# A change to a kernel

A Trainium2 kernel in raw Bass. Each change is traced through the code before it is run; then its result is given, and at the end why.

## The inputs

From the reference program:

~~~python
D_MODEL = 1024
BATCH = 1
SEQ = 512
DEPTH = 1
CHUNK = 64
Q_BLOCK = 128
D_CONV = D_MODEL // 2
CONV_WIDTH = 31
N_DIFF_HEADS = 4
DIFF_HEAD_DIM = 64
VALUE_HEAD_DIM = 2 * DIFF_HEAD_DIM
D_ATTN = N_DIFF_HEADS * VALUE_HEAD_DIM
D_IN = 2 * D_CONV + 3 * D_ATTN
REL_BUCKETS = 32
REL_MAX_DIST = 128
N_EXPERTS = 32
TOP_K = 4
D_FF = D_MODEL
SWIGLU_LIMIT = 7.0
SWIGLU_ALPHA = 1.702
MOE_BLOCK = 128
EPS = 1e-5
kernel_name = "hybrid_conv_diffattn_moe_block"
_drawn_inputs = setup_inputs
def setup_inputs(seed: int = 0) -> dict:
    key = jax.random.key(seed)
    ks = jax.random.split(key, 21)
    f32 = jnp.float32
    def nrm(k, shape, scale):
        return jax.random.normal(k, shape, f32) * scale
    return {
        "x": nrm(ks[0], (BATCH, SEQ, D_MODEL), 1.0),
        "norm_mix_g": 1.0 + nrm(ks[1], (DEPTH, D_MODEL), 0.02),
        "w_in": nrm(ks[2], (DEPTH, D_MODEL, D_IN), D_MODEL ** -0.5),
        "conv_w": nrm(ks[3], (DEPTH, CONV_WIDTH, D_CONV), CONV_WIDTH ** -0.5),
        "conv_b": nrm(ks[4], (DEPTH, D_CONV), 0.01),
        "conv_ln_g": 1.0 + nrm(ks[5], (DEPTH, D_CONV), 0.02),
        "conv_ln_b": nrm(ks[6], (DEPTH, D_CONV), 0.01),
        "q_norm_g": 1.0 + nrm(ks[7], (DEPTH, 2, DIFF_HEAD_DIM), 0.02),
        "k_norm_g": 1.0 + nrm(ks[8], (DEPTH, 2, DIFF_HEAD_DIM), 0.02),
        "lambda_qk": nrm(ks[9], (DEPTH, 4, DIFF_HEAD_DIM), 0.1),
        "subln_g": 1.0 + nrm(ks[10], (DEPTH, VALUE_HEAD_DIM), 0.02),
        "rel_bias": nrm(ks[11], (REL_BUCKETS, N_DIFF_HEADS), 0.5),
        "w_out": nrm(ks[12], (DEPTH, D_CONV + D_ATTN, D_MODEL), (D_CONV + D_ATTN) ** -0.5),
        "norm_ffn_g": 1.0 + nrm(ks[13], (DEPTH, D_MODEL), 0.02),
        "router_w": nrm(ks[14], (DEPTH, D_MODEL, N_EXPERTS), D_MODEL ** -0.5),
        "router_b": nrm(ks[15], (DEPTH, N_EXPERTS), 0.01),
        "w_gate_up": nrm(ks[16], (DEPTH, N_EXPERTS, D_MODEL, 2 * D_FF), D_MODEL ** -0.5),
        "b_gate_up": nrm(ks[17], (DEPTH, N_EXPERTS, 2 * D_FF), 0.01),
        "w_down": nrm(ks[18], (DEPTH, N_EXPERTS, D_FF, D_MODEL), D_FF ** -0.5),
        "b_down": nrm(ks[19], (DEPTH, N_EXPERTS, D_MODEL), 0.01),
    }
def setup_inputs(seed=0):
    import zlib
    import numpy as np
    out = dict(_drawn_inputs(seed))
    spreads = {}
    factors = {'conv_b': 3.393, 'conv_ln_b': 3.882, 'router_b': 3.047, 'b_gate_up': 8.0, 'b_down': 8.0}
    for name, (base, spread) in spreads.items():
        noise = np.random.default_rng([zlib.crc32(name.encode()), seed]).standard_normal(out[name].shape)
        drawn = base * np.exp(spread * noise) if base else spread * noise
        out[name] = __import__('jax').numpy.asarray(drawn.astype(out[name].dtype))
    for name, factor in factors.items():
        out[name] = (out[name] * factor).astype(out[name].dtype)
    return out
~~~

## The kernel

This version passes the check below. Parts that the changes do not touch are left out, as marked.

~~~python
import math
from contextlib import ExitStack
import concourse.bass as bass
from concourse import mybir
F32 = mybir.dt.float32
F32R = mybir.dt.float32r
I32 = mybir.dt.int32
U32 = mybir.dt.uint32
ALU = mybir.AluOpType
ACT = mybir.ActivationFunctionType
AX = mybir.AxisListType
P = 128
S, D = 512, 1024
T, KT = S // P, D // P
DC = 512
TAPS = 31
H, DH, DV = 4, 64, 128
BUCKETS, CHUNK = 32, 64
E, TOPK, FF = 32, 4, 1024
LIMIT, ALPHA = 7.0, 1.702
EPS = 1e-5
LAMBDA_INIT = 0.8 - 0.6 * math.exp(-0.3 * 0)
SCALE = DH ** -0.5
MASKED = -1e30
EXTRA = S * TOPK // P
ITEMS = E + EXTRA
PLACES = ITEMS + 4
NOWHERE = 1 << 20
REL = S + P
CW = 2048
RING, FRONT_RING, HI = 12, 6, 3
# ... lines 32 to 37 stand in the diff
    exact = half // 2
    table = np.zeros((BUCKETS, REL), np.float32)
    for i in range(REL - 1):
        rel = i - (S - 1)
# ... lines 42 to 50 left out
def build(nc, x, norm_mix_g, w_in, conv_w, conv_b, conv_ln_g, conv_ln_b, q_norm_g, k_norm_g,
# ... lines 52 to 54 left out
    with ctx:
        base = (nc.sbuf_base + 63) // 64 * 64
        def at(name, shape, dt, offset):
            return nc.alloc_sbuf_tensor_at(name, shape, dt, offset=base + offset)
        def sem(name):
            return ctx.enter_context(nc.semaphore(name))
        ring = at("ring", [P, RING, CW], F32, 0)
# ... lines 62 to 67 stand in the diff
        inv_dc = at("inv_dc", [P, P], F32, c0 + 1536)
        ones = at("ones", [P, P], F32, c0 + 2048)
        expert_of = at("expert_of", [P, P], F32, c0 + 2560)
        sel_up = at("sel_up", [P, P], F32R, c0 + 3072)
# ... lines 72 to 75 left out
        cw_sb = at("cw_sb", [P, 4, TAPS], F32, c0 + 5504)
# ... lines 77 to 80 left out
        qg, kg, sg = vecs[:, 20:21], vecs[:, 21:22], vecs[:, 22:23]
        eps, spare = vecs[:, 23:24], vecs[:, 29:30]
        lam2, rlam = vecs[:, 24:26], vecs[:, 26:28]
        stat = at("stat", [P, 48], F32, c0 + 6176)
        ss1, rstd1 = stat[:, 0:4], stat[:, 4:8]
        ss2, rstd2 = stat[:, 8:12], stat[:, 12:16]
        so, rstdo = stat[:, 16:32], stat[:, 32:48]
# ... lines 88 to 95 left out
        bias_hi = at("bias_hi", [P, H, S], F32R, up)
        bias_lo = at("bias_lo", [P, H, S], F32R, up + 8192)
        xs = at("xs", [P, T, D], F32, up + 16384)
        qT = at("qT", [P, H, S], F32, up + 16384)
        kT = at("kT", [P, H, S], F32, up + 24576)
        v_tok = at("v_tok", [P, T, DC], F32, up + 32768)
        pd = at("pd", [P, 2, S], F32, up + 40960)
        pdT = at("pdT", [P, 2, S], F32, up + 45056)
        rows_st = at("rows_st", [P, H, REL], F32, up + 32768)
        oneh = at("oneh", [BUCKETS, REL], F32, up + 43008)
        tab_b = at("tab_b", [BUCKETS, H, P], F32, up + 45568)
        tab = at("tab", [BUCKETS, H], F32, up + 47616)
        lqk = at("lqk", [P, 4, DH], F32, up + 47648)
        h1 = at("h1", [P, T, D], F32, r0)
        uT_hi = at("uT_hi", [P, KT, S], F32R, r0 + 16384)
        uT_lo = at("uT_lo", [P, KT, S], F32R, r0 + 32768)
        PAD = TAPS - 1
        u_pad = at("u_pad", [P, 4, S + PAD], F32, r0 + 49152)
        std = at("std", [P, S], F32, r0 + 49152)
        q_tok = at("q_tok", [P, T, DC], F32, r0 + 57856)
        sig_g = at("sig_g", [P, 4, S], F32, r0 + 57856)
        o_tok = at("o_tok", [P, T, DC], F32, r0 + 57856)
        acc = at("acc", [P, 4, S], F32, r0 + 66048)
        k_tok = at("k_tok", [P, T, DC], F32, r0 + 74240)
        bias_raw = at("bias_raw", [P, H, S], F32, r0 + 74240)
        prob = at("prob", [P, 2, 2, S], F32, r0 + 74240)
        ln_tmp = at("ln_tmp", [P, 4, S], F32, r0 + 24576)
        no_token = at("no_token", [P, P, 2], I32, r0 + 66048)
        junk = at("junk", [P, S], F32, r0 + 40960)
        cw_raw = at("cw_raw", [TAPS, DC], F32, r0 + 58880)
        lprod = at("lprod", [P, 2, DH], F32, r0 + 57856)
# ... lines 127 to 132 stand in the diff
        k0 = r0 + 78336
        lg = at("lg", [P, T, E], F32, k0)
        onehj = at("onehj", [P, 2, TOPK, E], F32, c0 + 3072)
# ... lines 136 to 160 left out
        psum = ctx.enter_context(nc.psum_tensor("psum", [P, 8 * 512], F32))
        def bank(i, n=1):
            return psum[:, i * 512:(i + n) * 512]
# ... lines 164 to 166 left out
        x_loaded = [sem(f"x_loaded{t}") for t in range(T)]
        slot_loaded = [sem(f"slot_loaded{s}") for s in range(RING)]
        tab_loaded, gmix_loaded, small_loaded = sem("tab_loaded"), sem("gmix_loaded"), sem("small_loaded")
        g_ffn_loaded, braw_loaded = sem("g_ffn_loaded"), sem("braw_loaded")
# ... lines 171 to 185 stand in the diff
            sem("scores_done"), sem("max_ready"), sem("exp_done"), sem("pd_ready"))
        pdT_done, pdT_evac, pv_done, o_evac, o_std, o_scaled = (
            sem("pdT_done"), sem("pdT_evac"), sem("pv_done"), sem("o_evac"), sem("o_std"), sem("o_scaled"))
# ... lines 189 to 211 left out
        aT_done, aT_hi_done, aT_ready, y_ready = (
            sem("aT_done"), sem("aT_hi_done"), sem("aT_ready"), sem("y_ready"))
        gd_ready, gdT_done, gdT_evac, bias_dn_done, bias_dn_added, bhl_pad = (
            sem("gd_ready"), sem("gdT_done"), sem("gdT_evac"), sem("bias_dn_done"), sem("bias_dn_added"),
            sem("bhl_pad"))
# ... lines 217 to 230 stand in the diff
            return (body + number // PER_ITEM + FRONT_USES[slot(number)] + 1) * 16
        def chunk(body, number):
            return body * PER_ITEM + number + N_FRONT
# ... lines 234 to 236 left out
        consts_total, small_total = [0], [0]
        block = ctx.enter_context(nc.Block())
        @block.sync
        def _(sp):
            for t in range(T):
                sp.dma_start(h1[:, t, :], x[t * P:(t + 1) * P, :]).then_inc(x_loaded[t], 16)
            for c in range(N_FRONT):
                if c == FRONT_RING:
                    sp.wait_ge(brow_evac, 2 * H)
                    sp.dma_start(bias_rows.rearrange("h (p c) -> p h c", p=P), rows_st[:, :, :]).then_inc(bias_stored, 16)
                    sp.wait_ge(bias_stored, 16)
# ... lines 248 to 262 stand in the diff
            def load_down(number, expert, j):
                src = w_down[expert, j * 2 * P:(j + 1) * 2 * P, :].rearrange("(k p) n -> p k n", p=P)
                sp.dma_start(ring[:, slot(number), :].rearrange("p (k n) -> p k n", k=2),
                             src).then_inc(slot_loaded[slot(number)], 16)
            sp.wait_ge(pv_done, len(units))
            for m in range(2 * UP + DOWN):
                if m == PER_ITEM - 3:
                    sp.wait_ge(hn_stored, 16 * T)
                if m == PER_ITEM - 1:
                    sp.wait_ge(xg_loaded, 16)
# ... lines 273 to 279 stand in the diff
                else:
                    load_down(m, 0, m - 2 * UP)
            sp.wait_ge(items_ready, 1)
            last = sp.value_load(last_item_i[0:1, 0:1], min_val=E - 1, max_val=ITEMS - 1)
# ... lines 284 to 304 left out
        def _(pool):
            n = 0
            def const(ins):
                nonlocal n
                n += 1
                ins.then_inc(consts, 1)
                pool.wait_ge(consts, n)
            const(nc.gpsimd.memset(ident[:, :], 0.0))
            const(nc.gpsimd.memset(tri[:, :], 1.0))
            const(nc.gpsimd.affine_select(out=ident[:, :], in_=ident[:, :], compare_op=ALU.not_equal,
# ... lines 315 to 321 stand in the diff
            const(nc.gpsimd.memset(no_token[:, :, 0:1], NOWHERE))
            const(nc.gpsimd.memset(no_token[:, :, 1:2], 0))
            for b in range(3):
                const(nc.gpsimd.memset(thr[b * E:(b + 1) * E], float(P * (b + 1))))
# ... lines 326 to 440 left out
        def _(act):
            act.dma_start(tab[:, :], rel_bias).then_inc(tab_loaded, 16)
# ... lines 443 to 463 stand in the diff
                act.wait_ge(xT_done, k + 1)
                nc.scalar.activation(uT_hi[:, k, :], bank(k), ACT.Copy, scale=gmix[:, k:k + 1]).then_inc(uhi_done, 1)
# ... lines 466 to 491 stand in the diff
                    act.wait_ge(qk_evac, (which * T + t) * (2 * H + 1) + 1)
                    for m in range(2 * H):
                        nc.scalar.activation(bank(first_bank + t)[:, m * DH:(m + 1) * DH], bank(first_bank + t)[:, m * DH:(m + 1) * DH],
                                             ACT.Square, accum_out=qk_ss[:, which, t * 8 + m:t * 8 + m + 1]).then_inc(qk_evac, 1)
                act.wait_ge(qk_evac, (which + 1) * T * (2 * H + 1))
                nc.scalar.activation(qk_rstd[:, which, :], qk_ss[:, which, :], ACT.Sqrt, bias=eps,
                                     scale=1.0 / DH).then_inc(qk_std, 1)
# ... lines 499 to 513 stand in the diff
                nk = (qb + 1) * P
                act.wait_ge(max_ready, i + 1)
                if i >= 2:
# ... lines 517 to 531 stand in the diff
            def deviation():
                act.wait_ge(var_done, 1)
                nc.scalar.activation(std[:, :], bank(7), ACT.Sqrt, bias=eps).then_inc(std_done, 1)
            def silu():
                act.wait_ge(normed, 1)
                for c in range(4):
                    nc.scalar.activation(ln_tmp[:, c, :], acc[:, c, :], ACT.Silu, bias=ln_b[:, c:c + 1],
# ... lines 539 to 565 stand in the diff
            act.dma_start(g_ffn[:, :], norm_ffn_g.partition_broadcast(P)).then_inc(g_ffn_loaded, 16)
            for t in range(T):
# ... lines 568 to 678 left out
        def _(dve):
            steps = 0
            def link(ins):
                nonlocal steps
                steps += 1
                ins.then_inc(dve_step, 1)
                dve.wait_ge(dve_step, steps)
            TT = nc.vector.tensor_tensor
# ... lines 687 to 702 stand in the diff
                dve.wait_ge(uhi_done, k + 1)
                STT(out=uT_lo[:, k, :], in0=bank(k), scalar=gmix[:, k:k + 1], in1=uT_hi[:, k, :].bitcast(F32),
                    op0=ALU.mult, op1=ALU.subtract).then_inc(u_ready, 1)
            lo_front(1)
            dve.wait_ge(small_loaded, 16 * small_total[0])
# ... lines 708 to 734 stand in the diff
                    else:
                        dve.wait_ge(conv_dve, dve_taps.index((c, w - 1)) + 1)
                        STT(out=acc[:, c, :], in0=u_pad[:, c, w:w + S], scalar=cw_sb[:, c, w:w + 1],
                            in1=acc[:, c, :], op0=ALU.mult, op1=ALU.add).then_inc(conv_dve, 1)
                    tap += 1
            def qk_scale(which, tok):
                dve.wait_ge(qk_std, which + 1)
                link(nc.vector.reciprocal(qk_rstd[:, which, :], qk_rstd[:, which, :]))
# ... lines 743 to 790 stand in the diff
            def norm():
# ... lines 792 to 795 left out
            def conv_lo():
                dve.wait_ge(conv_hi, 1)
                TT(uT_lo[:, 0:4, :], ln_tmp[:, :, :], uT_hi[:, 0:4, :].bitcast(F32), ALU.subtract).then_inc(mix_conv, 1)
            def add_tile(j):
# ... lines 800 to 802 left out
                else:
# ... lines 804 to 810 stand in the diff
                    row_max(i + 1)
# ... lines 812 to 818 stand in the diff
                add_tile(j)
            dve.wait_ge(o_std, 1)
            link(nc.vector.reciprocal(rstdo[:, :], rstdo[:, :]))
# ... lines 822 to 826 left out
            for t in range(T):
                cols = slice(t * P, (t + 1) * P)
# ... lines 829 to 1000 left out
        def _(pe):
            MM = nc.tensor.matmul
            def split_mm(o, s_hi, s_lo, m_hi, m_lo, first, last):
                MM(o, s_hi, m_hi, start=first, stop=False)
# ... lines 1005 to 1021 stand in the diff
                for h in range(H):
                    if which == 1:
                        pe.wait_ge(qT_evac, h + 1)
                    for t in range(T):
# ... lines 1026 to 1066 stand in the diff
                if i >= 2:
                    pe.wait_ge(exp_done, 2 * (i - 1))
# ... lines 1069 to 1075 left out
            pe.wait_ge(kT_evac, H)
            pe.wait_ge(v_evac, T)
# ... lines 1078 to 1085 stand in the diff
                pe.wait_ge(squared, 1)
                for c in range(4):
                    ins = MM(bank(7), inv_dc[:, :], ln_tmp[:, c, :], start=(c == 0), stop=(c == 3))
# ... lines 1089 to 1095 stand in the diff
                                   first=(kk == 0), last=(kk == 3))
                if done is not None:
                    ins.then_inc(done, 1)
            def tile_of_conv(j):
                if j == 0:
                    pe.wait_ge(mix_conv, 1)
                else:
                    pe.wait_ge(h1_conv, j)
# ... lines 1104 to 1121 stand in the diff
                ins.then_inc(pv_done, 1)
            for i in range(len(units)):
# ... lines 1124 to 1129 stand in the diff
                    tile_of_conv(i - FIRST_TILE)
                pe.wait_ge(pd_ready, i + 1)
                if i >= 2:
                    pe.wait_ge(pdT_evac, i - 1)
                for kb in range(qb + 1):
                    ins = nc.tensor.transpose(bank(4 + i % 2)[:, kb * P:(kb + 1) * P], pd[:, i % 2, kb * P:(kb + 1) * P], ident[:, :])
                ins.then_inc(pdT_done, 1)
                if i >= 1:
                    values(i - 1)
            values(len(units) - 1)
            for j in range(len(units) - FIRST_TILE, 2 * T - 1):
# ... lines 1141 to 1320 left out
~~~

## The check

Each version is built for the chip and then run in the instruction-level simulator with its race detector on. The run must end, and the outputs must be finite and agree with the reference within bounds. A version can fail by a data race, a semaphore race, a deadlock, NaN or inf, wrong values, a read of memory that it has not written, or a refusal by the build. The simulator fills memory that was never written with NaN and refuses most reads of bytes that still belong to an earlier tile.

## Change 1, to the kernel above

~~~diff
--- before.py
+++ after.py
@@ -32,6 +32,7 @@
 N_FRONT = 14
 PER_ITEM = 12
 UP, DOWN = 8, 4
+PE_TAPS = CW // P
 def bucket_onehot():
     import numpy as np
     half = BUCKETS // 2
@@ -62,6 +63,7 @@
         wlo = at("wlo", [P, RING, CW], F32R, 0)
         whi = at("whi", [P, HI, CW], F32R, RING * CW * 4)
         c0 = (RING + HI) * CW * 4
+        diag = at("diag", [P, PE_TAPS, P], F32, 5 * CW * 4)
         ident = at("ident", [P, P], F32, c0)
         ident_r = at("ident_r", [P, P], F32R, c0 + 512)
         tri = at("tri", [P, P], F32, c0 + 1024)
@@ -127,6 +129,7 @@
         qk_ss = at("qk_ss", [P, 2, 32], F32, c0 + 3072)
         qk_rstd = at("qk_rstd", [P, 2, 32], F32, c0 + 3328)
         att = at("att", [P, 2, 8], F32, c0 + 3584)
+        inv_sum = at("inv_sum", [P, T * H], F32, c0 + 3648)
         hn = at("hn", [P, T, D], F32, r0 + 49152)
         hnT = at("hnT", [P, 2, KT * P], F32, r0 + 66048)
         g_ffn = at("g_ffn", [P, D], F32, r0 + 74240)
@@ -171,15 +174,18 @@
         bias_stored, bias_loaded = sem("bias_stored"), sem("bias_loaded")
         table_filled, hn_stored = sem("table_filled"), sem("hn_stored")
         consts, cast_step, dve_step, act_step = sem("consts"), sem("cast_step"), sem("dve_step"), sem("act_step")
-        ss1_done, xs_done, xT_done, uhi_done, u_ready = (
-            sem("ss1_done"), sem("xs_done"), sem("xT_done"), sem("uhi_done"), sem("u_ready"))
+        eps_set, xs_done, xT_done, uhi_done, u_ready = (
+            sem("eps_set"), sem("xs_done"), sem("xT_done"), sem("uhi_done"), sem("u_ready"))
         tab_ready, brow_done, brow_evac, bias_masked, bhi_done, bias_split = (
             sem("tab_ready"), sem("brow_done"), sem("brow_evac"), sem("bias_masked"), sem("bhi_done"),
             sem("bias_split"))
         lam_sum, lam_exp = sem("lam_sum"), sem("lam_exp")
         hi_ready, lo_ready, chunk_used = sem("hi_ready"), sem("lo_ready"), sem("chunk_used")
-        a_evac, g_sig, conv_in, conv_dve = sem("a_evac"), sem("g_sig"), sem("conv_in"), sem("conv_dve")
+        g_sig, conv_in, conv_dve = sem("g_sig"), sem("conv_in"), sem("conv_dve")
         cw_turned, cw_ready = sem("cw_turned"), sem("cw_ready")
+        diag_ready, conv_pe, conv_sum = sem("diag_ready"), sem("conv_pe"), sem("conv_sum")
+        table_set, rstd1_root, rstd1_ready, qg_scaled, inv_ready = (
+            sem("table_set"), sem("rstd1_root"), sem("rstd1_ready"), sem("qg_scaled"), sem("inv_ready"))
         qk_evac, v_evac, qk_std, qk_scaled = sem("qk_evac"), sem("v_evac"), sem("qk_std"), sem("qk_scaled")
         qkT_done, qT_evac, kT_evac = sem("qkT_done"), sem("qT_evac"), sem("kT_evac")
         scores_done, max_ready, exp_done, pd_ready = (
@@ -217,14 +223,20 @@
         pool_passed = sem("pool_passed")
         out_stored = sem("out_stored")
         W_OUT = [(0, 0), (1, 0), (0, 1), (1, 1)]
-        dve_taps = [(c, w) for pair in ((2, 0), (3, 1)) for w in range(TAPS) for c in pair]
+        ROW_BANK, U_BANK = (3, 4, 6, 7), (0, 1, 4, 5)
+        FIRST_PE_TAP = TAPS - PE_TAPS
+        dve_taps = [(c, w) for w in range(TAPS) for c in (0, 1)]
+        dve_taps += [(2, 0), (3, 0)] + [(c, w) for w in range(1, FIRST_PE_TAP) for c in (2, 3)]
+        dve_taps += [(2, w) for w in range(FIRST_PE_TAP, TAPS)]
         DVE_TAPS = len(dve_taps)
-        MEAN, CENTRE, SQUARE, VARIANCE, DEVIATION, NORM, SILU, SPLIT, FIRST_TILE = 5, 6, 6, 7, 7, 8, 9, 10, 11
-        TAPS_BESIDE = 6
+        MEAN, CENTRE, SQUARE, VARIANCE, DEVIATION, NORM, SILU, SPLIT, FIRST_TILE = 6, 6, 6, 7, 7, 8, 8, 9, 10
+        TAPS_BESIDE = 5
+        PE_TAPS_BESIDE = (0, 4, 4, 4, 4)
         HI13 = FIRST_TILE + T
         LOGITS, RANKS = (2, 4, 5, 6), (3, 7, 2, 4)
         units = [(qb, h) for qb in range(T) for h in range(H)]
-        FRONT_USES = [sum(c % FRONT_RING == s for c in range(N_FRONT)) for s in range(RING)]
+        FRONT_SLOT = [0, 1, 2, 3, 4, 5, 0, 1, 2, 3, 4, 0, 1, 2]
+        FRONT_USES = [FRONT_SLOT.count(s) for s in range(RING)]
         def slot(number):
             return (number + FRONT_RING) % RING
         def loads(body, number):
@@ -248,15 +260,18 @@
                     sp.dma_start(bias_raw[:, :, :], bias_rows[:, P - 1:P - 1 + P * (REL - 1)]
                                  .rearrange("h (p c) -> p h c", c=REL - 1)[:, :, 0:S]).then_inc(bias_loaded, 16)
                 if c >= FRONT_RING:
-                    sp.wait_ge(chunk_used, c - FRONT_RING + 1)
-                if c < 10:
+                    sp.wait_ge(chunk_used, max(b for b in range(c) if FRONT_SLOT[b] == FRONT_SLOT[c]) + 1)
+                if c < 4:
+                    first = (c % 2) * DC + (c // 2) * 256
+                    src, parts = w_in[:, first:first + 256], KT
+                elif c < 10:
                     g, kh = c // 2, c % 2
-                    src = w_in[kh * 512:(kh + 1) * 512, g * DC:(g + 1) * DC]
+                    src, parts = w_in[kh * 512:(kh + 1) * 512, g * DC:(g + 1) * DC], 4
                 else:
                     n, kh = W_OUT[c - 10]
-                    src = w_out[kh * 512:(kh + 1) * 512, n * 512:(n + 1) * 512]
-                sp.dma_start(ring[:, c % FRONT_RING, :].rearrange("p (k n) -> p k n", k=4),
-                             src.rearrange("(k p) n -> p k n", p=P)).then_inc(slot_loaded[c % FRONT_RING], 16)
+                    src, parts = w_out[kh * 512:(kh + 1) * 512, n * 512:(n + 1) * 512], 4
+                sp.dma_start(ring[:, FRONT_SLOT[c], :].rearrange("p (k n) -> p k n", k=parts),
+                             src.rearrange("(k p) n -> p k n", p=P)).then_inc(slot_loaded[FRONT_SLOT[c]], 16)
             def load_up(number, expert, k):
                 sp.dma_start(ring[:, slot(number), :], w_gate_up[expert, k * P:(k + 1) * P, :]
                              ).then_inc(slot_loaded[slot(number)], 16)
@@ -273,7 +288,7 @@
                 if m >= PER_ITEM:
                     sp.wait_ge(chunk_used, chunk(0, m) - PER_ITEM + 1)
                 elif m >= FRONT_RING:
-                    last = max(c for c in range(N_FRONT) if c % FRONT_RING == slot(m))
+                    last = max(c for c in range(N_FRONT) if FRONT_SLOT[c] == slot(m))
                     sp.wait_ge(chunk_used, last + 1)
                 if m < 2 * UP:
                     load_up(m, m // UP, m % UP)
@@ -315,7 +330,6 @@
                                           fill=1.0, base=0, pattern=[[-1, P]], channel_multiplier=1))
             const(nc.gpsimd.affine_select(out=tri[:, :], in_=tri[:, :], compare_op=ALU.is_gt,
                                           fill=0.0, base=0, pattern=[[1, P]], channel_multiplier=-1))
-            const(nc.gpsimd.memset(eps, EPS))
             const(nc.gpsimd.memset(u_pad[:, :, 0:PAD], 0.0))
             const(nc.gpsimd.memset(inv_dc[:, :], 1.0 / DC))
             const(nc.gpsimd.memset(ones[:, :], 1.0))
@@ -443,21 +457,20 @@
             act.dma_start(oneh[:, :], onehot).then_inc(tab_loaded, 16)
             with nc.allow_non_contiguous_dma(reason="a vector of 4 KB, once"):
                 act.dma_start(gmix, norm_mix_g.rearrange("(k p) -> p k", p=P)).then_inc(gmix_loaded, 16)
-            act.wait_ge(consts, consts_total[0])
+            act.wait_ge(table_set, 1)
+            nc.scalar.activation(spare, spare, ACT.Sqrt).then_inc(table_set, 1)
             for t in range(T):
                 act.wait_ge(x_loaded[t], 16)
                 nc.scalar.activation(xs[:, t, :], h1[:, t, :], ACT.Square, accum_out=ss1[:, t:t + 1]).then_inc(act_step, 1)
-            act.wait_ge(act_step, T)
-            nc.scalar.activation(rstd1[:, :], ss1[:, :], ACT.Sqrt, bias=eps, scale=1.0 / D).then_inc(ss1_done, 1)
-            for h in range(H):
-                act.wait_ge(brow_done, h + 1)
-                nc.scalar.activation(rows_st[:, h, 0:512], bank(h), ACT.Copy).then_inc(brow_evac, 1)
-                nc.scalar.activation(rows_st[:, h, 512:REL], bank(4 + h)[:, 0:REL - 512], ACT.Copy).then_inc(brow_evac, 1)
+                act.wait_ge(act_step, t + 1)
+                if t == 0:
+                    act.wait_ge(eps_set, 1)
+                nc.scalar.activation(rstd1[:, t:t + 1], ss1[:, t:t + 1], ACT.Sqrt, bias=eps, scale=1.0 / D).then_inc(rstd1_root, 1)
             def hi_front(c):
-                act.wait_ge(slot_loaded[c % FRONT_RING], 16 * (c // FRONT_RING + 1))
+                act.wait_ge(slot_loaded[FRONT_SLOT[c]], 16 * FRONT_SLOT[:c + 1].count(FRONT_SLOT[c]))
                 if c >= HI:
                     act.wait_ge(chunk_used, c - HI + 1)
-                nc.scalar.activation(whi[:, c % HI, :], ring[:, c % FRONT_RING, :], ACT.Copy).then_inc(hi_ready, 1)
+                nc.scalar.activation(whi[:, c % HI, :], ring[:, FRONT_SLOT[c], :], ACT.Copy).then_inc(hi_ready, 1)
             hi_front(0)
             act.wait_ge(gmix_loaded, 16)
             for k in range(KT):
@@ -466,26 +479,36 @@
             hi_front(1)
             hi_front(2)
             nc.scalar.activation(ident_r[:, :], ident[:, :], ACT.Copy).then_inc(cast_step, 1)
-            act.wait_ge(bias_masked, 1)
-            nc.scalar.activation(bias_hi[:, :, :], bias_raw[:, :, :], ACT.Copy).then_inc(bhi_done, 1)
+            for h in range(H):
+                act.wait_ge(brow_done, h + 1)
+                nc.scalar.activation(rows_st[:, h, 0:512], bank(ROW_BANK[h]), ACT.Copy).then_inc(brow_evac, 1)
+                nc.scalar.activation(rows_st[:, h, 512:REL], bank(5)[:, h * P:(h + 1) * P], ACT.Copy).then_inc(brow_evac, 1)
             hi_front(3)
+            def diagonals():
+                act.wait_ge(cw_ready, 1)
+                act.wait_ge(chunk_used, 6)
+                for n in range(PE_TAPS):
+                    w = FIRST_PE_TAP + n
+                    nc.scalar.activation(diag[:, n, :], ident[:, :], ACT.Copy,
+                                         scale=cw_sb[:, 3, w:w + 1]).then_inc(diag_ready, 1)
             act.wait_ge(chunk_used, 2)
-            for c in range(4):
-                nc.scalar.activation(u_pad[:, c, PAD:PAD + S], bank(c), ACT.Copy).then_inc(a_evac, 1)
+            act.wait_ge(lam_sum, 1)
+            for c in range(2):
+                nc.scalar.activation(sig_g[:, c, :], bank(2 + c), ACT.Sigmoid).then_inc(g_sig, 1)
             hi_front(4)
             hi_front(5)
             act.wait_ge(chunk_used, 4)
-            act.wait_ge(cw_turned, 1)
-            act.wait_ge(lam_sum, 1)
-            for c in range(4):
-                nc.scalar.activation(sig_g[:, c, :], bank(4 + c), ACT.Sigmoid).then_inc(g_sig, 1)
+            for c in range(2):
+                nc.scalar.activation(sig_g[:, 2 + c, :], bank(6 + c), ACT.Sigmoid).then_inc(g_sig, 1)
             hi_front(6)
+            act.wait_ge(bias_masked, 1)
+            nc.scalar.activation(bias_hi[:, :, :], bias_raw[:, :, :], ACT.Copy).then_inc(bhi_done, 1)
             hi_front(7)
             def qk_out(which, tok, first_bank, used):
                 act.wait_ge(chunk_used, used)
                 for t in range(T):
                     if which == 0 and t == 0:
-                        act.wait_ge(conv_in, 1)
+                        act.wait_ge(conv_in, 4)
                     if which == 1 and t == 0:
                         act.wait_ge(bias_split, 1)
                     nc.scalar.activation(tok[:, t, :], bank(first_bank + t), ACT.Copy).then_inc(qk_evac, 1)
@@ -499,15 +522,19 @@
             hi_front(8)
             qk_out(0, q_tok, 0, 6)
             hi_front(9)
-            hi_front(10)
             qk_out(1, k_tok, 4, 8)
-            hi_front(11)
+            diagonals()
+            act.wait_ge(qg_scaled, 1)
             for h in range(H):
                 act.wait_ge(qkT_done, h + 1)
                 nc.scalar.activation(qT[:, h, :], bank(4 + h), ACT.Copy, scale=qg).then_inc(qT_evac, 1)
             act.wait_ge(chunk_used, 10)
             for t in range(T):
                 nc.scalar.activation(v_tok[:, t, :], bank(t), ACT.Copy).then_inc(v_evac, 1)
+            for h in range(H):
+                act.wait_ge(qkT_done, H + h + 1)
+                nc.scalar.activation(kT[:, h, :], bank(4 + h), ACT.Copy, scale=kg).then_inc(kT_evac, 1)
+            act.wait_ge(lam_sum, 1)
             nc.scalar.activation(lam2[:, :], lam2[:, :], ACT.Exp).then_inc(lam_exp, 1)
             def exps(i):
                 qb, h = units[i]
@@ -517,15 +544,17 @@
                     act.wait_ge(pd_ready, i - 1)
                 for m in range(2):
                     nc.scalar.activation(prob[:, i % 2, m, 0:nk], bank(2 * (i % 2) + m)[:, 0:nk], ACT.Exp,
-                                         bias=att[:, i % 2, 2 + m:3 + m], scale=SCALE,
+                                         bias=att[:, i % 2, 2 + m:3 + m],
                                          accum_out=att[:, i % 2, 4 + m:5 + m]).then_inc(exp_done, 1)
-            def o_out(qb):
-                act.wait_ge(pv_done, H * (qb + 1))
-                nc.scalar.activation(o_tok[:, qb, :], bank(6), ACT.Copy).then_inc(o_evac, 1)
-                act.wait_ge(o_evac, qb * (H + 1) + 1)
-                for h in range(H):
-                    nc.scalar.activation(junk[:, h * DV:(h + 1) * DV], o_tok[:, qb, h * DV:(h + 1) * DV],
-                                         ACT.Square, accum_out=so[:, qb * H + h:qb * H + h + 1]).then_inc(o_evac, 1)
+            def o_out(i):
+                qb, h = units[i]
+                cols = slice(h * DV, (h + 1) * DV)
+                act.wait_ge(pv_done, i + 1)
+                act.wait_ge(inv_ready, i + 1)
+                nc.scalar.activation(o_tok[:, qb, cols], bank(6)[:, cols], ACT.Copy,
+                                     scale=inv_sum[:, i:i + 1]).then_inc(o_evac, 1)
+                nc.scalar.activation(junk[:, cols], bank(6)[:, cols], ACT.Square, scale=inv_sum[:, i:i + 1],
+                                     accum_out=so[:, i:i + 1]).then_inc(o_evac, 1)
             def square_centred():
                 act.wait_ge(centred, 1)
                 nc.scalar.activation(ln_tmp[:, :, :], acc[:, :, :], ACT.Square).then_inc(squared, 1)
@@ -539,27 +568,26 @@
                                          scale=ln_g[:, c:c + 1]).then_inc(silu_done, 1)
                 act.wait_ge(silu_done, 4)
                 nc.scalar.activation(uT_hi[:, 0:4, :], ln_tmp[:, :, :], ACT.Copy).then_inc(conv_hi, 1)
-            beside = {SQUARE: square_centred, DEVIATION: deviation, SILU: silu, HI13: lambda: hi_front(13)}
+            beside = {0: lambda: hi_front(10), 1: lambda: hi_front(11), 2: lambda: hi_front(12),
+                      SQUARE: square_centred, DEVIATION: deviation, SILU: silu, HI13: lambda: hi_front(13)}
             exps(0)
             for i in range(len(units)):
                 qb, h = units[i]
                 if i + 1 < len(units):
                     exps(i + 1)
-                if i == 1:
-                    hi_front(12)
                 act.wait_ge(pdT_done, i + 1)
                 if i >= 2:
                     act.wait_ge(pv_done, i - 1)
                 nc.scalar.activation(pdT[:, i % 2, 0:(qb + 1) * P], bank(4 + i % 2)[:, 0:(qb + 1) * P],
                                      ACT.Copy).then_inc(pdT_evac, 1)
-                if h == 0 and qb > 0:
-                    o_out(qb - 1)
+                if i > 0:
+                    o_out(i - 1)
                 if i in beside:
                     beside[i]()
             if len(units) <= HI13:
                 hi_front(13)
-            o_out(T - 1)
-            act.wait_ge(o_evac, T * (H + 1))
+            o_out(len(units) - 1)
+            act.wait_ge(o_evac, 2 * len(units))
             nc.scalar.activation(rstdo[:, :], so[:, :], ACT.Sqrt, bias=eps, scale=1.0 / DV).then_inc(o_std, 1)
             act.wait_ge(mix_conv, 1)
             act.wait_ge(pd_ready, len(units))
@@ -687,16 +715,18 @@
             TS = nc.vector.tensor_scalar
             STT = nc.vector.scalar_tensor_tensor
             COPY = nc.vector.tensor_copy
+            nc.vector.memset(spare, 1.0).then_inc(table_set, 1)
+            nc.vector.memset(eps, EPS).then_inc(eps_set, 1)
+            for t in range(T):
+                dve.wait_ge(rstd1_root, t + 1)
+                link(nc.vector.reciprocal(rstd1[:, t:t + 1], rstd1[:, t:t + 1]))
+                TS(xs[:, t, :], h1[:, t, :], rstd1[:, t:t + 1], None, ALU.mult).then_inc(xs_done, 1)
             dve.wait_ge(tab_loaded, 32)
             for h in range(H):
-                TS(tab_b[:, h, :], tab[:, h:h + 1].to_broadcast([BUCKETS, P]), 1.0 / SCALE, None, ALU.mult).then_inc(tab_ready, 1)
-            dve.wait_ge(ss1_done, 1)
-            link(nc.vector.reciprocal(rstd1[:, :], rstd1[:, :]))
-            for t in range(T):
-                TS(xs[:, t, :], h1[:, t, :], rstd1[:, t:t + 1], None, ALU.mult).then_inc(xs_done, 1)
+                COPY(tab_b[:, h, :], tab[:, h:h + 1].to_broadcast([BUCKETS, P])).then_inc(tab_ready, 1)
             def lo_front(c):
                 dve.wait_ge(hi_ready, c + 1)
-                TT(wlo[:, c % FRONT_RING, :], ring[:, c % FRONT_RING, :], whi[:, c % HI, :].bitcast(F32),
+                TT(wlo[:, FRONT_SLOT[c], :], ring[:, FRONT_SLOT[c], :], whi[:, c % HI, :].bitcast(F32),
                    ALU.subtract).then_inc(lo_ready, 1)
             lo_front(0)
             for k in range(KT):
@@ -708,27 +738,26 @@
             lq = lqk[:, :, :].rearrange("p (a b) d -> p a b d", b=2)
             link(TT(lprod[:, :, :], lq[:, :, 0, :], lq[:, :, 1, :], ALU.mult))
             nc.vector.tensor_reduce(out=lam2[:, :], in_=lprod[:, :, :], axis=AX.X, op=ALU.add).then_inc(lam_sum, 1)
+            lo_front(2)
             dve.wait_ge(cw_turned, 1)
-            COPY(cw_sb[:, :, :], bank(4)[:, 0:4 * 32].rearrange("p (c w) -> p c w", c=4)[:, :, 0:TAPS]).then_inc(cw_ready, 1)
-            dve.wait_ge(bias_loaded, 16)
-            nc.vector.memset(bias_raw[0:CHUNK, :, S - CHUNK:S], MASKED / SCALE).then_inc(bias_masked, 1)
-            lo_front(2)
-            dve.wait_ge(bhi_done, 1)
-            TT(bias_lo[:, :, :], bias_raw[:, :, :], bias_hi[:, :, :].bitcast(F32), ALU.subtract).then_inc(bias_split, 1)
+            COPY(cw_sb[:, :, :], bank(2)[:, 0:4 * 32].rearrange("p (c w) -> p c w", c=4)[:, :, 0:TAPS]).then_inc(cw_ready, 1)
+            TS(qg, qg, SCALE, None, ALU.mult).then_inc(qg_scaled, 1)
             lo_front(3)
-            lo_front(4)
-            lo_front(5)
-            dve.wait_ge(g_sig, 4)
-            dve.wait_ge(a_evac, 4)
-            TT(u_pad[:, :, PAD:], u_pad[:, :, PAD:], sig_g[:, :, :], ALU.mult).then_inc(conv_in, 1)
+            def gated(c):
+                dve.wait_ge(g_sig, c + 1)
+                TT(u_pad[:, c, PAD:], bank(U_BANK[c]), sig_g[:, c, :], ALU.mult).then_inc(conv_in, 1)
+            def split_bias():
+                dve.wait_ge(bhi_done, 1)
+                TT(bias_lo[:, :, :], bias_raw[:, :, :], bias_hi[:, :, :].bitcast(F32), ALU.subtract).then_inc(bias_split, 1)
             tap = 0
             def conv(count):
                 nonlocal tap
                 for c, w in dve_taps[tap:tap + count]:
                     if tap == 0:
-                        dve.wait_ge(conv_in, 1)
                         dve.wait_ge(cw_ready, 1)
                         dve.wait_ge(table_filled, 16)
+                    if w == 0:
+                        dve.wait_ge(conv_in, c + 1)
                     if w == 0:
                         TS(acc[:, c, :], u_pad[:, c, 0:S], cw_sb[:, c, 0:1], cb[:, c:c + 1], ALU.mult,
                            ALU.add).then_inc(conv_dve, 1)
@@ -743,48 +772,56 @@
                 v = tok[:, :, :].rearrange("p t (m d) -> p (t m) d", d=DH)
                 TT(v, v, qk_rstd[:, which, :].unsqueeze(2).to_broadcast([P, T * 2 * H, DH]),
                    ALU.mult).then_inc(qk_scaled, 1)
+            gated(0)
+            gated(1)
+            conv(4)
+            lo_front(4)
+            conv(18)
+            dve.wait_ge(bias_loaded, 16)
+            nc.vector.memset(bias_raw[0:CHUNK, :, S - CHUNK:S], MASKED).then_inc(bias_masked, 1)
+            gated(2)
+            gated(3)
+            lo_front(5)
+            conv(6)
             lo_front(6)
-            conv(20)
+            conv(10)
+            split_bias()
             lo_front(7)
             conv(20)
             lo_front(8)
-            conv(18)
+            conv(6)
             qk_scale(0, q_tok)
             lo_front(9)
-            conv(18)
-            lo_front(10)
-            conv(16)
+            conv(12)
             qk_scale(1, k_tok)
-            lo_front(11)
-            for h in range(H):
-                dve.wait_ge(qkT_done, H + h + 1)
-                TS(kT[:, h, :], bank(4 + h), kg, None, ALU.mult).then_inc(kT_evac, 1)
+            conv(2)
             dve.wait_ge(lam_exp, 1)
-            link(nc.vector.memset(rlam[:, 0:1], 1.0))
             link(TT(rlam[:, 1:2], lam2[:, 1:2], lam2[:, 0:1], ALU.subtract))
             link(TS(rlam[:, 1:2], rlam[:, 1:2], LAMBDA_INIT, None, ALU.subtract))
             def row_max(i):
                 qb, h = units[i]
                 nk = (qb + 1) * P
                 dve.wait_ge(scores_done, i + 1)
-                link(nc.vector.tensor_reduce(
-                    out=att[:, i % 2, 0:2],
+                nc.vector.tensor_reduce(
+                    out=att[:, i % 2, 2:4],
                     in_=bank(2 * (i % 2), 2).rearrange("p (m k) -> p m k", m=2)[:, :, 0:nk],
-                    axis=AX.X, op=ALU.max))
-                TS(att[:, i % 2, 2:4], att[:, i % 2, 0:2], -SCALE, None, ALU.mult).then_inc(max_ready, 1)
+                    axis=AX.X, op=ALU.max, negate=True).then_inc(max_ready, 1)
             def difference(i):
                 qb, h = units[i]
                 nk = (qb + 1) * P
                 dve.wait_ge(exp_done, 2 * i + 2)
-                link(nc.vector.reciprocal(att[:, i % 2, 6:8], att[:, i % 2, 4:6]))
-                link(TT(att[:, i % 2, 6:8], att[:, i % 2, 6:8], rlam[:, :], ALU.mult))
+                link(nc.vector.reciprocal(att[:, i % 2, 6:7], att[:, i % 2, 5:6]))
+                link(TS(att[:, i % 2, 7:8], att[:, i % 2, 4:5], att[:, i % 2, 6:7], rlam[:, 1:2], ALU.mult, ALU.mult))
                 if i == 0:
                     dve.wait_ge(bias_stored, 16)
                 if i >= 2:
                     dve.wait_ge(pdT_done, i - 1)
-                link(TS(pd[:, i % 2, 0:nk], prob[:, i % 2, 1, 0:nk], att[:, i % 2, 7:8], None, ALU.mult))
-                STT(out=pd[:, i % 2, 0:nk], in0=prob[:, i % 2, 0, 0:nk], scalar=att[:, i % 2, 6:7],
-                    in1=pd[:, i % 2, 0:nk], op0=ALU.mult, op1=ALU.add).then_inc(pd_ready, 1)
+                STT(out=pd[:, i % 2, 0:nk], in0=prob[:, i % 2, 1, 0:nk], scalar=att[:, i % 2, 7:8],
+                    in1=prob[:, i % 2, 0, 0:nk], op0=ALU.mult, op1=ALU.add).then_inc(pd_ready, 1)
+                nc.vector.reciprocal(inv_sum[:, i:i + 1], att[:, i % 2, 4:5]).then_inc(inv_ready, 1)
+            def add_pe_taps():
+                dve.wait_ge(conv_pe, 1)
+                TT(acc[:, 3, :], bank(7), acc[:, 3, :], ALU.add).then_inc(conv_sum, 1)
             def centre():
                 dve.wait_ge(mean_done, 1)
                 TT(acc[:, :, :], acc[:, :, :], bank(7).unsqueeze(1).to_broadcast([P, 4, S]), ALU.subtract).then_inc(centred, 1)
@@ -804,7 +841,11 @@
                     dve.wait_ge(chunk_used, 10 + n + 1)
                 cols = slice(n * 512, (n + 1) * 512)
                 TT(h1[:, t, cols], bank(7), h1[:, t, cols], ALU.add).then_inc(h1_conv, 1)
-            beside = {CENTRE: centre, NORM: norm, SPLIT: conv_lo, 13: lambda: lo_front(12)}
+            def conv_end():
+                conv(DVE_TAPS)
+                add_pe_taps()
+            beside = {MEAN - 1: conv_end, CENTRE: centre, CENTRE + 1: lambda: lo_front(10), NORM: norm, SPLIT: conv_lo,
+                      SPLIT + 1: lambda: lo_front(11), 13: lambda: lo_front(12)}
             row_max(0)
             for i in range(len(units)):
                 if i + 1 < len(units):
@@ -812,7 +853,8 @@
                 if i > FIRST_TILE:
                     add_tile(i - FIRST_TILE - 1)
                 difference(i)
-                conv(TAPS_BESIDE if i < MEAN else DVE_TAPS)
+                if i < MEAN - 1:
+                    conv(TAPS_BESIDE)
                 if i in beside:
                     beside[i]()
             for j in range(len(units) - FIRST_TILE - 1, 2 * T - 2):
@@ -1005,17 +1047,15 @@
                 MM(o, s_lo, m_hi, start=False, stop=False)
                 return MM(o, s_hi, m_lo, start=False, stop=last)
             pe.wait_ge(consts, consts_total[0])
-            pe.wait_ge(tab_ready, H)
-            for h in range(H):
-                MM(bank(h), tab_b[:, h, :], oneh[:, 0:512], start=True, stop=True)
-                MM(bank(4 + h)[:, 0:REL - 512], tab_b[:, h, :], oneh[:, 512:REL], start=True, stop=True).then_inc(brow_done, 1)
-            for k in range(KT):
-                if k == 0:
-                    pe.wait_ge(brow_evac, 2 * H)
-                    pe.wait_ge(xs_done, T)
-                for t in range(T):
+            for t in range(T):
+                pe.wait_ge(xs_done, t + 1)
+                for k in range(KT):
                     ins = nc.tensor.transpose(bank(k)[:, t * P:(t + 1) * P], xs[:, t, k * P:(k + 1) * P], ident[:, :])
-                ins.then_inc(xT_done, 1)
+                    if t == T - 1:
+                        ins.then_inc(xT_done, 1)
+            def bias_row(h):
+                MM(bank(ROW_BANK[h]), tab_b[:, h, :], oneh[:, 0:512], start=True, stop=True)
+                MM(bank(5)[:, h * P:(h + 1) * P], tab_b[:, h, :], oneh[:, 512:REL], start=True, stop=True).then_inc(brow_done, 1)
             def turn_qk(which, tok):
                 pe.wait_ge(qk_scaled, which + 1)
                 pe.wait_ge(qk_evac, 2 * T * (2 * H + 1))
@@ -1026,41 +1066,64 @@
                         ins = nc.tensor.transpose(bank(4 + h)[:, t * P:(t + 1) * P],
                                                   tok[:, t, h * 2 * DH:(h + 1) * 2 * DH], ident[:, :])
                     ins.then_inc(qkT_done, 1)
-            for c in range(10):
+            for c in range(4):
+                pe.wait_ge(lo_ready, c + 1)
+                if c == 1:
+                    pe.wait_ge(cw_ready, 1)
+                if c == 2:
+                    pe.wait_ge(brow_evac, 2 * H)
+                W_hi, W_lo = whi[:, c % HI, :], wlo[:, FRONT_SLOT[c], :]
+                for o in range(2):
+                    if c == 1 and o == 1:
+                        pe.wait_ge(brow_evac, 2)
+                    for k in range(KT):
+                        if c == 0 and o == 0:
+                            pe.wait_ge(u_ready, k + 1)
+                        wc = slice(k * 256 + o * P, k * 256 + (o + 1) * P)
+                        ins = split_mm(bank(2 * c + o), W_hi[:, wc], W_lo[:, wc], uT_hi[:, k, :], uT_lo[:, k, :],
+                                       first=(k == 0), last=(k == KT - 1))
+                ins.then_inc(chunk_used, 1)
+                if c == 0:
+                    pe.wait_ge(small_loaded, 16 * small_total[0])
+                    for o in range(4):
+                        ins = nc.tensor.transpose(bank(2)[:, o * 32:o * 32 + TAPS], cw_raw[:, o * P:(o + 1) * P],
+                                                  ident[0:TAPS, 0:TAPS])
+                    ins.then_inc(cw_turned, 1)
+                    pe.wait_ge(tab_ready, H)
+                    for h in range(H):
+                        bias_row(h)
+            for c in range(4, 10):
                 g, kh, first_bank = c // 2, c % 2, 4 * (c // 2 % 2)
                 pe.wait_ge(lo_ready, c + 1)
-                if c < 2:
-                    pe.wait_ge(u_ready, 4 + 4 * c)
-                if c == 2:
-                    pe.wait_ge(cw_ready, 1)
                 if c == 4:
-                    pe.wait_ge(a_evac, 4)
+                    pe.wait_ge(conv_in, 2)
                 if c == 6:
-                    pe.wait_ge(g_sig, 4)
+                    pe.wait_ge(conv_in, 4)
                 if c == 8:
                     pe.wait_ge(qk_evac, T * (2 * H + 1))
-                W_hi, W_lo = whi[:, c % HI, :], wlo[:, c % FRONT_RING, :]
+                W_hi, W_lo = whi[:, c % HI, :], wlo[:, FRONT_SLOT[c], :]
                 for o in range(4):
                     for kk in range(4):
                         k, cols = 4 * kh + kk, slice(o * P, (o + 1) * P)
                         wk = slice(kk * 512, (kk + 1) * 512)
-                        ends = dict(first=(k == 0), last=(k == KT - 1))
-                        if g < 2:
-                            wc = slice(kk * 512 + o * P, kk * 512 + (o + 1) * P)
-                            ins = split_mm(bank(first_bank + o), W_hi[:, wc], W_lo[:, wc], uT_hi[:, k, :], uT_lo[:, k, :], **ends)
-                        else:
-                            ins = split_mm(bank(first_bank + o), uT_hi[:, k, cols], uT_lo[:, k, cols], W_hi[:, wk], W_lo[:, wk], **ends)
+                        ins = split_mm(bank(first_bank + o), uT_hi[:, k, cols], uT_lo[:, k, cols], W_hi[:, wk], W_lo[:, wk],
+                                       first=(k == 0), last=(k == KT - 1))
                     if c == 9 and o == 2:
                         turn_qk(0, q_tok)
                 ins.then_inc(chunk_used, 1)
-                if c == 0:
-                    pe.wait_ge(u_ready, KT)
-                    pe.wait_ge(small_loaded, 16 * small_total[0])
-                    for o in range(4):
-                        ins = nc.tensor.transpose(bank(4)[:, o * 32:o * 32 + TAPS], cw_raw[:, o * P:(o + 1) * P],
-                                                  ident[0:TAPS, 0:TAPS])
-                    ins.then_inc(cw_turned, 1)
             turn_qk(1, k_tok)
+            tap = 0
+            def conv_taps(count):
+                nonlocal tap
+                for n in range(tap, tap + count):
+                    w = FIRST_PE_TAP + n
+                    if n == 0:
+                        pe.wait_ge(conv_in, 4)
+                    pe.wait_ge(diag_ready, n + 1)
+                    ins = MM(bank(7), diag[:, n, :], u_pad[:, 3, w:w + S], start=(n == 0), stop=(n == PE_TAPS - 1))
+                tap += count
+                if count and tap == PE_TAPS:
+                    ins.then_inc(conv_pe, 1)
             def scores(i):
                 qb, h = units[i]
                 nk = (qb + 1) * P
@@ -1078,8 +1141,11 @@
             pe.wait_ge(bias_split, 1)
             pe.wait_ge(cast_step, 1)
             def mean_part(c):
-                pe.wait_ge(conv_dve, dve_taps.index((c, TAPS - 1)) + 1)
-                ins = MM(bank(7), inv_dc[:, :], acc[:, c, :], start=(c == 2), stop=(c == 1))
+                if c == 3:
+                    pe.wait_ge(conv_sum, 1)
+                else:
+                    pe.wait_ge(conv_dve, dve_taps.index((c, TAPS - 1)) + 1)
+                ins = MM(bank(7), inv_dc[:, :], acc[:, c, :], start=(c == 3), stop=(c == 1))
                 if c == 1:
                     ins.then_inc(mean_done, 1)
             def variance():
@@ -1089,7 +1155,7 @@
                 ins.then_inc(var_done, 1)
             def half_rows(o, c, t, done):
                 n, kh = W_OUT[c - 10]
-                W_hi, W_lo = whi[:, c % HI, :], wlo[:, c % FRONT_RING, :]
+                W_hi, W_lo = whi[:, c % HI, :], wlo[:, FRONT_SLOT[c], :]
                 for kk in range(4):
                     k, cols, wk = 4 * kh + kk, slice(t * P, (t + 1) * P), slice(kk * 512, (kk + 1) * 512)
                     ins = split_mm(o, uT_hi[:, k, cols], uT_lo[:, k, cols], W_hi[:, wk], W_lo[:, wk],
@@ -1104,18 +1170,17 @@
                 c = 10 + j // T
                 pe.wait_ge(lo_ready, c + 1)
                 half_rows(bank(7), c, j % T, tile_done if j % T < T - 1 else chunk_used)
-            def last_means():
-                mean_part(3)
-                mean_part(1)
-            beside = {MEAN - 2: lambda: mean_part(2), MEAN - 1: lambda: mean_part(0), MEAN: last_means,
-                      VARIANCE: variance}
+            def means():
+                for c in (3, 2, 0, 1):
+                    mean_part(c)
+            beside = {MEAN: means, VARIANCE: variance}
             scores(0)
             scores(1)
             def values(i):
                 qb, h = units[i]
                 pe.wait_ge(pdT_evac, i + 1)
                 if h == 0 and qb >= 1:
-                    pe.wait_ge(o_evac, (qb - 1) * (H + 1) + 1)
+                    pe.wait_ge(o_evac, 2 * H * qb)
                 for kb in range(qb + 1):
                     ins = MM(bank(6)[:, h * DV:(h + 1) * DV], pdT[:, i % 2, kb * P:(kb + 1) * P],
                              v_tok[:, kb, h * DV:(h + 1) * DV], start=(kb == 0), stop=(kb == qb))
@@ -1124,6 +1189,8 @@
                 qb, h = units[i]
                 if i + 2 < len(units):
                     scores(i + 2)
+                if i < len(PE_TAPS_BESIDE):
+                    conv_taps(PE_TAPS_BESIDE[i])
                 if i in beside:
                     beside[i]()
                 if FIRST_TILE <= i < FIRST_TILE + 2 * T:
~~~

### Trace

1. Hunks in order.
- PE_TAPS = 2048/128 = 16; `diag` [P,16,P] F32 at byte 40960; `inv_sum` at c0+3648.
- Semaphores `eps_set`, `table_set`, `rstd1_root`, `rstd1_ready`, `qg_scaled`, `inv_ready`, `diag_ready`, `conv_pe` and `conv_sum` come; `ss1_done` and `a_evac` go. New bank maps, tap list, step numbers and FRONT_SLOT.
- SP: chunks 0 to 3 become 1024x256 pieces; slots follow FRONT_SLOT.
- Pool: the eps memset goes.
- ACT: per-tile root, later row evacuation, diagonals, kT, per-unit `o_out`.
- DVE: eps, spare, `gated`, conv counts, negated max, unnormalised `pd`, `inv_sum`, `add_pe_taps`.
- PE: transposes by t, bias rows after chunk 0, conv taps in bank 7, means in one place.

2. Slots. FRONT_SLOT is 0,1,2,3,4,5,0,1,2,3,4,0,1,2. Waits before reloading: c=6 needs chunk_used 1, c=10 needs 5, c=11 needs 7 (b=6), c=13 needs 9 (b=8). Each is the previous user plus one. ACT's load target for c=12 is 16*3=48, the third load of slot 1. Uses are 3,3,3,2,2,1, total 14. Item load m=6 maps to slot 0 and waits 12; m=8 maps to slot 2 and waits 14. These counts agree.

3. Does `diag` overwrite live weights? It is 16*128*4=8192 bytes, exactly slot 5, whose only front user is c=5. ACT waits `chunk_used, 6`. The next load of slot 5 is m=11, which waits chunk_used 6, but SP first waits `pv_done, len(units)`. Those matmuls follow every tap on PE, where matmuls complete in order. Closed.

4. Start. DVE sets spare and eps; ACT waits table_set 1, then raises it to 2 itself, so only DVE's increment can meet the wait. eps_set precedes the first root. ACT lost its consts wait, yet its first use of `ident` follows xT_done, and PE waited consts. `small_loaded` reaches ACT's kg through qg_scaled. The gmix wait stays.

5. Early banks. Transposes fill banks 0-7. Chunk 0 writes bank 0 after u_ready 1 and has waited u_ready 8 by k=7, before bank 1. The cw transpose (bank 2) and rows (3,4,6,7,5) follow. Chunk 1: bank 2 after cw_ready, bank 3 after brow_evac 2. Chunk 2 (4,5) and chunk 3 (6,7) follow brow_evac 8. a columns land in 0,1,4,5, gates in 2,3,6,7; U_BANK and the sigmoids match. Chunk 4 needs conv_in 2, chunk 6 needs conv_in 4; each conv_in also implies the matching g_sig.

6. Aliases. sig_g covers lprod and cw_raw. ACT waits chunk_used 2 (PE issues chunk 1 after cw_ready) and lam_sum. q_tok over sig_g waits conv_in 4; k_tok over bias_raw waits bias_split. v_tok over rows_st: the bias_masked wait implies bias_loaded, itself after the store. prob over k_tok follows qkT_done 8.

7. Is there a cycle in the front? ACT's rows need PE after chunk 0, which needs lo_ready 1 and u_ready 8; cw_ready needs lo_front(2), hence hi_ready 3, which ACT gives before the rows. DVE's bias_loaded needs brow_evac 8 through SP, met by then. bhi_done follows hi_front(6), which needs chunk_used 4; PE has lo_ready 4 for that. split_bias precedes lo_front(7), and hi_front(8) needs chunk_used 6, given by lo_ready 6. turn_qk(0) needs qk_evac 72, from qk_out(1) at chunk_used 8. No cycle.

8. Taps. The list holds 62+2+28+16=108. Front counts 4+18+6+10+20+6+12+2=78, then 5 beside each of i=0..4 makes 103, and conv_end does 5. PE does 0+4+4+4+4=16, w=15..30 of channel 3. Bank 7 is free after kT_evac 4. DVE adds it after conv_pe; acc[3]'s last DVE tap is index 91, and (2,16) waits conv_dve 93. mean_part(3) waits conv_sum and starts the group; c=1 stops it.

9. Pipeline: conv_end at 5, means and centre at 6, variance 7, norm and silu 8, split 9, first tile 10. lo_front(10) at 7, lo_front(11) at 10 before PE's tile 4 at 14. hi_front(13) at 14 follows chunk_used 11 from tile 3 at 13. DVE adds tiles 0..4 in the loop, then 5; PE's tail is tile 6. Each wait is met by an earlier or same trip.

10. Arithmetic. att7 = sum0/sum1*(-lambda); pd = prob0 - lambda*sum0/sum1*prob1; scaling by 1/sum0 gives the old difference. SCALE moved into qg, with the table and mask no longer divided. `negate=True` must negate the result for the exp bias; the Trainium skill does not say. The two pointer scalars are both fp32. The removed rlam[:,0:1] memset has no printed reader.

11. Does exps(i+2) overwrite att 4:5 before the `inv_sum` reciprocal, issued after pd_ready, has read it? exps(i+2) waits max_ready i+3 from row_max(i+2), queued behind that reciprocal. VectorE is strict FIFO; a dispatched successor alone would not prove completion, but here the increment sits on a later engine instruction that must itself finish. Between them also stand linked instructions or conv taps. Ordered. inv_sum ends at c0+3712, inside onehj's span; DVE reuses that after o_std. Who else owns c0+3584 is in left-out lines.

12. Bank 6. values(i) waits pdT_evac i+1, which ACT gives before o_out(i-1). So PE may write head h+1's 128 columns while ACT reads head h's. Bytes are disjoint; a new qb waits o_evac 8*qb (8 before unit 4, raised by o_out(0..3)). Clearing bits by start leaves finished data intact. Still, the Trainium skill's PSUM page says TensorE writing and ScalarE reading one bank and quadrant at once collide on the chip, whatever the columns. Bank 5 has the same shape: row h is read while row h+1 is written. Bytes never race in either place. Whether the check's detector counts a bank rather than bytes is not shown.

13. Weighing. No byte race, cycle, short count or unwritten read was found. The riskiest access is ACT's per-head read of bank 6 beside PE's next head, guarded by bytes through `pe.wait_ge(o_evac, 2 * H * qb)` and `act.wait_ge(pv_done, i + 1)`. If banks are policed, B is the failure, first at bank 5. The forecast leans to a pass.

Verdict before the run: it passes the check (chance of passing: 69 in 100).

### Result

The version failed with a data race.

~~~text
PsumBankConflict: PSUM bank conflict (core 0): Activation READ(psum) and the earlier PE WRITE(psum) both use PSUM bank 5, partitions 0-31, and nothing orders them: the earlier instruction is PE instruction #92 and engine Activation is only synchronized with PE instructions through #86.
Prior Instruction I-2447 :  PE Matmult out=[dt.float32@psum_set+2944:[[4096, 128], [1, 128]]] in=[dt.float32@oneh_82_set+512:[[640, 32], [1, 128]], dt.float32@tab_b_83_set+384:[[512, 32], [1, 128]]] start_tensor_calc=True stop_tensor_calc=True tile_size=(32, 128) tile_position=(0, 0)  update:S[brow_done]++1
Current Instruction I-695 : ACT Activation out=[dt.float32@rows_st_81_set+512:[[2560, 128], [1, 128]]] in=[dt.float32@psum_set+2560:[[4096, 128], [1, 128]], 0, 1, 0] func=ActivationFunctionType.Copy  update:S[brow_evac]++1
~~~

## Trying a fix

Step 12 found it. PE #92 is row 3's tail (2944 = 2560 + 3 * 128); Activation reads row 0's tail at 2560, ordered only through #86, row 0's. Reads must wait for all four `bias_row` calls. Bank 6 needs `values(i)` to wait for `o_out(i - 1)`.

~~~diff
--- before.py
+++ after.py
@@ -481,5 +481,5 @@
             nc.scalar.activation(ident_r[:, :], ident[:, :], ACT.Copy).then_inc(cast_step, 1)
             for h in range(H):
-                act.wait_ge(brow_done, h + 1)
+                act.wait_ge(brow_done, H)
                 nc.scalar.activation(rows_st[:, h, 0:512], bank(ROW_BANK[h]), ACT.Copy).then_inc(brow_evac, 1)
                 nc.scalar.activation(rows_st[:, h, 512:REL], bank(5)[:, h * P:(h + 1) * P], ACT.Copy).then_inc(brow_evac, 1)
@@ -1180,6 +1180,6 @@
                 qb, h = units[i]
                 pe.wait_ge(pdT_evac, i + 1)
-                if h == 0 and qb >= 1:
-                    pe.wait_ge(o_evac, 2 * H * qb)
+                if i >= 1:
+                    pe.wait_ge(o_evac, 2 * i)
                 for kb in range(qb + 1):
                     ins = MM(bank(6)[:, h * DV:(h + 1) * DV], pdT[:, i % 2, kb * P:(kb + 1) * P],
~~~

PE issues all four rows without needing `brow_evac`, so waiting for `H` cannot block it. `o_out(i - 1)` raises `o_evac` to 2 * i and needs only `values(i - 1)` and `inv_ready` i, both earlier than `values(i)`; no cycle appears. The other printed banks are handed over whole. What remains is a second fault hidden behind the first, in aliases or left-out lines, since the run stopped early. A pass is likely. Chance of passing: 85 in 100.

The patched version passed the check.

The run confirms that the two hunks together pass; neither was run alone, and the patched version was not run on a chip. The message names bank 5 alone; the conflict in bank 6 is read from the printed waits. The patch cures the fault, giving up the reads of rows 0 to 2 beside later rows and each head's evacuation beside the next head's product. "needs only `values(i - 1)` and `inv_ready` i" is false: `o_out(i - 1)` also queues behind `exps(i + 1)` and the `pdT` copy, which waits for `pdT_done` i + 1. PE issues the scores and the transposes that these two need before `values(i)`, so there is still no cycle.

## Why change 1 failed

By the Trainium skill's PSUM page, TensorE writing and ScalarE reading one bank and quadrant together collide even at disjoint columns, and reads can return wrong data, so the fault is real on the chip too. Before the change each row had `bank(h)` and `bank(4 + h)` to itself, and bank 6 was copied once per block, between `pv_done` and `o_evac` waits.

The trace in hindsight. Step 12 found both places and cited the collision rule. It then set them aside with "Whether the check's detector counts a bank rather than bytes is not shown". By the cited rule the chip itself counts the bank, so disjoint bytes were no reason to set the places aside, and the run shows that the detector counts it too. Step 13 looked for races by bytes alone, named bank 5 only as the first failure "if banks are policed", and leaned to a pass at 69.

Step 5 had listed the rows as banks "(3,4,6,7,5)" and checked only later chunks against them, not head against head inside bank 5.

Step 11 also overstates. "Between them also stand linked instructions or conv taps" fails at trips 11 and 12, where no entry of `beside` falls. At trip 11 `inv_sum`'s reciprocal is followed directly by `row_max(12 + 1)`. Only the later increment behind it on VectorE's strict FIFO queue is left to carry that order.

To carry over. When a change packs outputs that had a PSUM bank each into column slices of one bank, or evacuates a shared bank slice by slice, check that any two accesses by different engines among TensorE, ScalarE and VectorE to one bank and 32-partition quadrant, reads included, are ordered one way or the other, whatever the columns.
